# A change to a kernel

A Trainium2 kernel in raw Bass. Each change is traced through the code before it is run; then its result is given, and at the end why.

## The inputs

From the reference program:

~~~python
D_MODEL = 1024
BATCH = 1
SEQ = 256
DEPTH = 2
N_MIXERS = 2
N_CONV_LAYERS = (DEPTH + 1) // 2
N_ATTN_LAYERS = DEPTH // 2
D_FF = 2816
CONV_WIDTH = 31
DIFF_HEAD_DIM = 64
N_DIFF_HEADS = D_MODEL // (2 * DIFF_HEAD_DIM)
Q_BLOCK = 128
EPS = 1e-6
kernel_name = "hybrid_conformer_conv_diff_attn_macaron"
_drawn_inputs = setup_inputs
def setup_inputs(seed: int = 0) -> dict:
    key = jax.random.key(seed)
    ks = jax.random.split(key, 24)
    D, F, W, H, d = D_MODEL, D_FF, CONV_WIDTH, N_DIFF_HEADS, DIFF_HEAD_DIM
    NC, NA = N_CONV_LAYERS, N_ATTN_LAYERS
    nrm = lambda k, shape, s: jax.random.normal(k, shape, jnp.float32) * s
    gain = lambda k, shape: 1.0 + nrm(k, shape, 0.02)
    return {
        "x": nrm(ks[0], (BATCH, SEQ, D), 1.0),
        "ffn_norm": gain(ks[1], (DEPTH, 2, D)),
        "ffn_w_in": nrm(ks[2], (DEPTH, 2, D, 2 * F), D ** -0.5),
        "ffn_w_out": nrm(ks[3], (DEPTH, 2, F, D), F ** -0.5),
        "mix_norm": gain(ks[4], (DEPTH, D)),
        "conv_w_in": nrm(ks[5], (NC, D, 2 * D), D ** -0.5),
        "conv_b_in": nrm(ks[6], (NC, 2 * D), 0.02),
        "conv_dw": nrm(ks[7], (NC, W, D), W ** -0.5),
        "conv_dw_b": nrm(ks[8], (NC, D), 0.02),
        "conv_ln_g": gain(ks[9], (NC, D)),
        "conv_ln_b": nrm(ks[10], (NC, D), 0.02),
        "conv_w_out": nrm(ks[11], (NC, D, D), D ** -0.5),
        "conv_b_out": nrm(ks[12], (NC, D), 0.02),
        "attn_w_qkv": nrm(ks[13], (NA, D, 3 * D), D ** -0.5),
        "attn_q_norm": gain(ks[14], (NA, d)),
        "attn_k_norm": gain(ks[15], (NA, d)),
        "attn_lq1": nrm(ks[16], (NA, d), 0.1),
        "attn_lk1": nrm(ks[17], (NA, d), 0.1),
        "attn_lq2": nrm(ks[18], (NA, d), 0.1),
        "attn_lk2": nrm(ks[19], (NA, d), 0.1),
        "attn_subln_g": gain(ks[20], (NA, 2 * d)),
        "attn_w_out": nrm(ks[21], (NA, D, D), D ** -0.5),
    }
def setup_inputs(seed=0):
    import zlib
    import numpy as np
    out = dict(_drawn_inputs(seed))
    spreads = {}
    factors = {'ffn_norm': 3.373,
     'mix_norm': 2.917,
     'conv_b_in': 3.73,
     'conv_ln_g': 3.484,
     'conv_ln_b': 3.742,
     'attn_q_norm': 7.459,
     'attn_k_norm': 7.827,
     'attn_subln_g': 6.488}
    for name, (base, spread) in spreads.items():
        noise = np.random.default_rng([zlib.crc32(name.encode()), seed]).standard_normal(out[name].shape)
        drawn = base * np.exp(spread * noise) if base else spread * noise
        out[name] = __import__('jax').numpy.asarray(drawn.astype(out[name].dtype))
    for name, factor in factors.items():
        out[name] = (out[name] * factor).astype(out[name].dtype)
    return out
~~~

## The kernel

This version passes the check below. Parts that the changes do not touch are left out, as marked.

~~~python
import math
from contextlib import ExitStack
import numpy as np
import concourse.bass as bass
from concourse import mybir
ALU = mybir.AluOpType
ACT = mybir.ActivationFunctionType
F32 = mybir.dt.float32
F32R = mybir.dt.float32r
AX_X = mybir.AxisListType.X
P = 128
D = 1024
T = 256
TT = T // P
KT = D // P
F = 2816
W = 31
PAD = W - 1
# ... lines 19 to 25 left out
CH = 256
FCH = F // CH
BANK = 512
UNIT = 2048
HALF = UNIT // 2
RAW = 3
RING = 6
AHEAD = 4
PIECED = 3
WARM = 10
XT_PIECES = [1, 2, 4, 8]
FIRST_CHUNKS = 3
MIX = 7552
VK = 4
DVE_TILES = 3
PAIRS = -(-W // 2)
ROWS = W + 3
PC = 64
GROUPS = (D - VK * P) // PC
SHIFTS = 16
LAG = SHIFTS - 1
HALVES = 2 * GROUPS
HALF_COLS = SHIFTS * PC
DIAG_RING = 4
STAGES = [("ffn", 0, 0, FCH), ("conv", 0, 0, 2 * D // BANK), ("ffn", 0, 1, FCH),
# ... lines 51 to 64 left out
CONV, ATTN = 1, 4
OUT_GROUPS = [(0, 4), (4, 2), (6, 2)]
POWERS = [("turn", 0, 0), ("turn", 1, 0), ("ln", 0, 0), ("turn", 2, 0), ("turn", 3, 0), ("turn", 4, 0)] \
    + [("qk", m, t) for m in range(4) for t in range(TT)] \
    + [("out", g, t) for g in range(len(OUT_GROUPS)) for t in range(TT)] + [("turn", 5, 0)]
POWER_AT = {key: n for n, key in enumerate(POWERS)}
# ... lines 71 to 81 left out
TAPS_DONE = [DVE_TILES * W - LATE - 2, DVE_TILES * W - LATE - 1, DVE_TILES * W]
def trunk(nc, x, ffn_norm, mix_norm, conv_b_in, conv_b_out,
          attn_q_norm, attn_k_norm, attn_lq1, attn_lk1, attn_lq2, attn_lk2, attn_subln_g,
          shape_ident, x_turned, shape_dist, conv_table, conv_diags, units, out):
    with ExitStack() as ctx:
        def sb(name, shape, dt=F32):
            return ctx.enter_context(nc.sbuf_tensor(name, shape, dt))
        def sem(name):
            return ctx.enter_context(nc.semaphore(name))
# ... lines 91 to 94 left out
        xg = sb("xg", [P, TT, D])
        gain = sb("gain", [P, 2, D])
        a_hi = sb("a_hi", [P, KT, T], F32R)
        a_lo = sb("a_lo", [P, KT, T], F32R)
        h_hi = sb("h_hi", [P, 2, 2, T], F32R)
        h_lo = sb("h_lo", [P, 2, 2, T], F32R)
        hs = sb("hs", [P, 2, TT, CH])
        hid, sil = hs[:, 0, :, :], hs[:, 1, :, :]
        ident = sb("ident", [P, P])[:, :]
# ... lines 104 to 107 left out
        exponent = sb("exponent", [P, 8])
        diags = sb("diags", [P, DIAG_RING, HALF_COLS])
        mix = sb("mix", [P, MIX])
        junk = mix[:, 0:2 * BANK].rearrange("p (t n) -> p t n", t=TT)
        acc = ctx.enter_context(nc.psum_tensor("acc", [P, 4, BANK], F32))
        pg = ctx.enter_context(nc.psum_tensor("pg", [P, 2, BANK], F32))
        pt = ctx.enter_context(nc.psum_tensor("pt", [P, 2, BANK], F32))
# ... lines 115 to 121 stand in the diff
        at += GROUPS * (LAG + P)
        gain0 = mix[:, at - KT:at]
        x_and_gain = mix[:, at - KT:at + KT * T]
        cv = mix[:, at:at + KT * T].rearrange("p (k n) -> p k n", k=KT)
        at += KT * T
        cv2 = cv[:, VK:KT, :].rearrange("p k (h n) -> p (k h) n", h=2)
        table = mix[:, at:at + KT * ROWS + GROUPS]
        chan = mix[:, at:at + KT * ROWS].rearrange("p (k w) -> p k w", k=KT)
        at += KT * ROWS
        group_b = mix[:, at:at + GROUPS]
        at += GROUPS
        b_out = mix[:, at:at + D]
        at += D
        bn = mix[:, at:at + 48].rearrange("p (t a s) -> p t a s", t=2, a=4)
        at += 48
        mv = mix[:, at:at + 4].rearrange("p (t a) -> p t a", t=2)
        at += 4
        ln_v, ln_r, ln_b = mix[:, at:at + 2], mix[:, at + 2:at + 4], mix[:, at + 4:at + 6]
        at += 6
        warm = mix[:, at:at + 1]
        at += 1
        assert at <= MIX
        b_in = xg
        hT = cv[:, 0:2, :]
        xT = cv
        at = 0
        qT = mix[:, at:at + H * T].rearrange("p (h n) -> p h n", h=H)
        at += H * T
        kT = mix[:, at:at + H * T].rearrange("p (h n) -> p h n", h=H)
        at += H * T
        vv = mix[:, at:at + TT * D].rearrange("p (t n) -> p t n", t=TT)
        at += TT * D
        spread = diags.rearrange("p r n -> p (r n)")
        aT = spread[:, 0:AT_SLOTS * T].rearrange("p (s b n) -> p s b n", s=AT_SLOTS, b=TT)
        sc = spread[:, AT_SLOTS * T:(AT_SLOTS + 2 * SC_SLOTS) * T].rearrange("p (s c n) -> p s c n", s=SC_SLOTS, c=2)
        bias = hs[:, 1, :, :]
        o_sb = gain[:, 0, :].rearrange("p (t n) -> p t n", t=TT)
        small = mix[:, at:at + 448]
        at += 448
        assert at <= MIX
# ... lines 162 to 179 left out
        hi_done = sem("hi_done")
# ... lines 181 to 194 left out
        xg_ready = sem("xg_ready")
# ... lines 196 to 204 left out
        chunk_out = sem("chunk_out")
# ... lines 206 to 216 left out
        cv_taken = sem("cv_taken")
        bin_loaded = [sem("bin_loaded0"), sem("bin_loaded1")]
        sig_done = sem("sig_done")
# ... lines 220 to 222 left out
        u_placed = sem("u_placed")
        tap_done = sem("tap_done")
        product_done = sem("product_done")
        pair_summed = sem("pair_summed")
        c_turned = sem("c_turned")
        ln_b_set = sem("ln_b_set")
        ln_done = [sem(f"ln_done{j}") for j in range(KT // 2)]
        n_turned = sem("n_turned")
# ... lines 231 to 258 left out
            return c == FCH - 1 or s == 0 and c < FIRST_CHUNKS
        def out_factors(of, g, t):
            h0, count = OUT_GROUPS[g]
            return of[:, t, h0:h0 + count]
        def out_heads(of, g):
            h0, count = OUT_GROUPS[g]
# ... lines 265 to 273 stand in the diff
            return (pg[:, 1, :], pt[:, 0, :], pt[:, 1, :])[kt // 2 - 1][:, kt % 2 * T:(kt % 2 + 1) * T]
        @block.sync
        def _(sp):
            def load(n):
                if n >= RAW:
                    sp.wait_ge(lo_done, 2 * (n - RAW + 1))
# ... lines 280 to 289 left out
            def load_xt(i):
                cols = slice(KT + XT_PIECES[i - 1] * T if i else 0, KT + XT_PIECES[i] * T)
# ... lines 292 to 303 left out
            sp.dma_start(ident, shape_ident).then_inc(ident_loaded, 16)
            for n in range(PIECED, UNITS):
# ... lines 306 to 310 left out
                if n == UNIT0[CONV] + 12:
# ... lines 312 to 320 left out
        def _(pool):
            gains = [ffn_norm[0, 0], mix_norm[0], ffn_norm[0, 1], ffn_norm[1, 0], mix_norm[1], ffn_norm[1, 1]]
            def load_gain(n):
                pool.dma_start(gain[:, n % 2, :], gains[n].partition_broadcast(P)).then_inc(gain_loaded[n % 2], 16)
            def load_diags(h):
                pool.dma_start(diags[:, h, :], conv_diags[h]).then_inc(diag_loaded[h], 16)
            def sum_pair(p):
                n = min(2, W - 2 * p) * T
                pool.wait_ge(product_done, min(2 * p + 2, W))
                if p > 1:
                    pool.wait_ge(pair_summed, p - 1)
                nc.gpsimd.tensor_tensor(pair_sum[:, 0:n], pair_sum[:, 0:n], pair_at(p)[:, 0:n], ALU.add).then_inc(pair_summed, 1)
            def set_bias(h):
                if h >= 2:
                    pool.wait_ge(mx_done, 2 * h - 2)
                nc.gpsimd.tensor_scalar(bias[:, h % 2, :], dist, -2.0 ** (-8.0 * (h + 1) / H), None, ALU.mult).then_inc(bias_set, 1)
# ... lines 337 to 340 left out
            for n, (kind, a, t) in enumerate(POWERS):
                src, dst = {"turn": lambda: (msq[:, a, :], rstd[:, a, :]), "ln": lambda: (ln_v, ln_r),
                            "qk": lambda: (grp[:, t, :], grr[:, t, :]),
                            "out": lambda: (out_factors(gro, a, t), out_factors(grro, a, t))}[kind]()
                if kind == "qk" and a == t == 0:
                    pool.wait_ge(chunk_out, 2 * OUT0[ATTN])
# ... lines 347 to 349 left out
                if kind == "turn" and a == CONV:
                    for half in range(2):
                        pool.wait_ge(turned, 4 * (CONV - 1) + 2 * half + 2)
# ... lines 353 to 357 left out
                if kind == "qk" and t == 1:
                    for h in ([2], [3], [4, 5, 6, 7], [])[a]:
                        set_bias(h)
                if kind == "turn" and a == 0:
                    pool.wait_ge(hi_done, 2 * 12)
                    load_gain(1)
                    pool.wait_ge(hi_done, 2 * 14)
                    pool.dma_start(dist[:, :], shape_dist).then_inc(dist_loaded, 16)
# ... lines 366 to 376 stand in the diff
                        pool.wait_ge(hi_done, 2 * (20 + 2 * h))
                        load_diags(h)
                if kind == "turn" and a == CONV:
                    for p in range(1, PAIRS):
                        sum_pair(p)
                    pool.wait_ge(pair_summed, PAIRS - 1)
# ... lines 383 to 388 stand in the diff
                    with nc.allow_non_contiguous_dma(reason="per-feature vectors, once"):
                        for c in range(2):
                            for b, v in enumerate((attn_q_norm, attn_k_norm)):
                                pool.dma_start(gq[c * DH:(c + 1) * DH, b:b + 1],
                                               v[0].rearrange("(d a) -> d a", a=1)).then_inc(at_loaded, 16)
                        pool.dma_start(gs, attn_subln_g[0].rearrange("(d a) -> d a", a=1)).then_inc(at_loaded, 16)
                    for b, v in enumerate((attn_lq1, attn_lk1, attn_lq2, attn_lk2)):
                        pool.dma_start(lam4[:, b, :], v[0].partition_broadcast(P)).then_inc(at_loaded, 16)
        @block.tensor
        def _(pe):
            def unit_ready(n, i=0):
                pe.wait_ge(lo_done, 2 * (n + 1) + i * 2 * RING)
            def products(dst, stat_hi, stat_lo, moves, first, last, begins, ends=None, rests=None):
                for j, (m_hi, _) in enumerate(moves):
                    mm = pe.matmul(dst[j], stat_hi, m_hi, start=first, stop=False)
                    if begins and j == 0:
                        mm.then_inc(unit_begun, 1)
                for j, (_, m_lo) in enumerate(moves):
                    pe.matmul(dst[j], stat_hi, m_lo, start=False, stop=False)
                if rests is not None:
                    pe.wait_ge(s_lo_done, rests)
                for j, (m_hi, _) in enumerate(moves):
                    mm = pe.matmul(dst[j], stat_lo, m_hi, start=False, stop=last)
                    if ends is not None:
                        mm.then_inc(ends, 1)
            def first_unit(n, part, banks, hooks={}, i=0, norm=None):
# ... lines 415 to 418 left out
                if norm is not None:
                    pieces.sort(key=lambda piece: piece[1])
                for j, (k, t) in enumerate(pieces):
                    if j in hooks:
                        hooks[j]()
                    if norm is not None and k == 0:
                        pe.wait_ge(a_lo_done, 4 * norm + 2 * part + t + 1)
# ... lines 426 to 433 left out
                    products([banks[t]], a_hi[:, kt, tok], a_lo[:, kt, tok], [(hi[:, cols], lo[:, cols])],
                             kt == 0, end, j == 0, chunk_done if end else None)
            def early_unit(n, banks):
                for k in range(4):
# ... lines 438 to 443 left out
                    pe.wait_ge(hi_done if k % 2 else even_hi_done, 2 * n + k // 2 + 1)
# ... lines 445 to 482 left out
            def turn(r, half, t):
                pe.wait_ge(xg_ready, 4 * (r - 1) + 2 * half + t + 1)
                if half:
                    pe.wait_ge(a_lo_done, 4 * r + t + 1)
                for k in range(4):
                    mm = pe.transpose(pt[:, t, k * P:(k + 1) * P], xg[:, t, half * BANK + k * P:half * BANK + (k + 1) * P], ident)
# ... lines 489 to 493 left out
            def enter(s, banks):
# ... lines 495 to 498 left out
                turn(s, 0, 1)
                first_unit(UNIT0[s], 0, banks, {5: lambda: turn(s, 1, 0), 6: lambda: turn(s, 1, 1)}, norm=s)
                first_unit(UNIT0[s] + 1, 1, banks, norm=s)
            def ffn(s):
# ... lines 503 to 505 left out
                def turn_gated(c):
                    if s == c == 0:
                        pe.wait_ge(ident_loaded, 16)
                    pe.wait_ge(chunk_out, 2 * (o0 + c + 1))
                    for k in range(2):
                        for t in range(TT):
                            mm = pe.transpose(pt[:, 0, (2 * k + t) * P:(2 * k + t + 1) * P],
                                              hid[:, t, k * P:(k + 1) * P], ident)
# ... lines 514 to 519 left out
                def chunk(c, i, first):
                    if c > 1:
                        pe.wait_ge(chunk_out, 2 * (o0 + c) + i * 4)
# ... lines 523 to 538 left out
            def conv(s):
                u, c0 = UNIT0[s], CHUNK0[s]
                chunks = STAGES[s][3]
                def turn_u(c):
                    pe.wait_ge(chunk_out, 2 * (c0 + c + 1))
                    if c >= 2:
                        pe.wait_ge(u_placed, 2 * c - 2)
                    for k in range(2):
                        for t in range(TT):
                            mm = pe.transpose(pt[:, c % 2, (2 * k + t) * P:(2 * k + t + 1) * P],
                                              hid[:, t, k * P:(k + 1) * P], ident)
                    mm.then_inc(u_turned, 1)
                for c in range(chunks):
                    banks = [(acc if c % 2 else pg)[:, t, :] for t in range(TT)]
                    if c >= 2:
                        pe.wait_ge(chunk_out, 2 * (c0 + c - 1))
                    if c == 0:
                        enter(s, banks)
# ... lines 557 to 567 stand in the diff
                            pe.wait_ge(diag_loaded_again[h % DIAG_RING], 16 * (h // DIAG_RING))
                        for i in range(SHIFTS // 2):
                            b = h % 2 * (SHIFTS // 2) + i
                            mm = pe.matmul(sums(g), diags[:, h % DIAG_RING, i * P:(i + 1) * P],
                                           up2[:, g, LAG - b:LAG - b + P], start=b == 0, stop=b == SHIFTS - 1)
                        mm.then_inc(diag_used, 1)
                def turn_group(g):
                    pe.wait_ge(cv_taken, g + 1)
                    k, half = VK + g // 2, g % 2
                    at = k % 2 * P + half * PC
                    return pe.transpose(by_parity(k // 2)[:, :, at:at + PC], cv2[:, g, :], ident)
                def turn_tile(k):
                    if k < DVE_TILES:
                        pe.wait_ge(tap_done, TAPS_DONE[k | 1 if k < 2 else k])
                    else:
                        pe.wait_ge(pair_summed, PAIRS)
                    for i in range(2):
                        mm = pe.transpose(by_parity(k // 2)[:, i, k % 2 * P:(k % 2 + 1) * P],
                                          cv[:, k, :].rearrange("p (m i) -> p i m", i=2)[:, i, :], ident)
                    return mm
                pe.wait_ge(pad_zero, 2)
                taps(0)
                taps(1)
                turn_u(chunks - 1)
                taps(2)
                taps(3)
                pe.wait_ge(u_placed, KT)
                taps(4)
                taps(5)
                for g in range(3):
                    turn_group(g)
                turn_group(3).then_inc(c_turned, 1)
# ... lines 600 to 611 stand in the diff
                        for i in range(2):
                            mm = pe.transpose(norm_turn(2 * j + k)[:, i * P:(i + 1) * P],
                                              xg[:, i, (2 * j + k) * P:(2 * j + k + 1) * P], ident)
                    mm.then_inc(n_turned, 1)
                def keep_warm(count):
                    spare = w_hi[(u + 2 * chunks) % RING]
# ... lines 618 to 627 stand in the diff
                    if w == 0:
                        hooks[2] = lambda: pe.wait_ge(act_done, 2)
                        hooks[3] = lambda: norm_back(2)
                    if w == 1:
                        hooks[1] = lambda: norm_back(3)
                    second_unit(s, u + 2 * chunks + w, a_left(w), w == 0, False, hooks, by_tile=w == 0, rests=2 * w + 1)
                pe.wait_ge(s_lo_done, KT)
                second_unit(s, u + 2 * chunks + KT // 2 - 1, a_left(KT // 2 - 1), False, True)
            def attn(s):
# ... lines 637 to 642 left out
                def turn_q(m, t):
                    pe.wait_ge(qn_done, TT * m + t + 1)
                    pt_free(t)
                    for k in range(GROUP):
                        mm = pe.transpose(pt[:, t, k * P:(k + 1) * P],
                                          xg[:, 0, t * BANK + k * P:t * BANK + (k + 1) * P], ident)
# ... lines 649 to 663 left out
                def turn_p(n):
                    pe.wait_ge(pr_done, n + 1)
                    pt_free(0)
                    for b in range(n % TT + 1):
                        mm = pe.transpose(pt[:, 0, b * P:(b + 1) * P], sc[:, n % SC_SLOTS, 0, b * P:(b + 1) * P], ident)
                    mm.then_inc(p_turned, 1)
                    reads[0]["p"] = n + 1
                def values(n):
# ... lines 672 to 675 left out
                    for b in range(t + 1):
                        mm = pe.matmul(pt[:, 1, 0:P], aT[:, n % AT_SLOTS, b, :], vv[:, b, h * P:(h + 1) * P],
# ... lines 678 to 680 left out
                def turn_o(g, t):
                    pe.wait_ge(on_done, TT * g + t + 1)
                    pt_free(t)
                    for k in range(OUT_GROUPS[g][1]):
                        mm = pe.transpose(pt[:, t, k * P:(k + 1) * P], out_heads(o_sb[:, t, :], g)[:, k * P:(k + 1) * P], ident)
# ... lines 686 to 730 left out
        def _(act):
            def round_half(n, half, i=0):
                if half == 0:
                    act.wait_ge(raw_ready[n % RAW], 16 * (n // RAW + (n % RAW >= PIECED)) + i * (16 * RING // RAW))
                    if n >= RING:
                        act.wait_ge(unit_begun, n - RING + 2 + i * RING)
                cols = slice(half * HALF, (half + 1) * HALF)
                nc.scalar.copy(w_hi[n % RING][:, cols], raw[n % RAW][:, cols]).then_inc(hi_done, 1)
# ... lines 739 to 745 left out
            def turn(r, half, t):
                act.wait_ge(turned, 4 * (r - 1) + 2 * half + t + 1)
                nc.scalar.copy(a_hi[:, 4 * half:4 * half + 4, t * P:(t + 1) * P],
                               pt[:, t, :].rearrange("p (k n) -> p k n", k=4)).then_inc(a_hi_done, 1)
# ... lines 750 to 766 left out
            def ffn(s):
                f, u, c0 = FFN0[s], UNIT0[s], CHUNK0[s]
                def gate(c, i=0):
                    for t in range(TT):
                        act.wait_ge(chunk_done, 2 * (c0 + c) + t + 1 + i * 4)
# ... lines 772 to 774 left out
                def hidden(c, i=0):
                    act.wait_ge(hid_turned, FCH * f + c + 1 + i * 2)
                    nc.scalar.copy(h_hi[:, c % 2, :, :].rearrange("p k n -> p (k n)"),
                                   pt[:, 0, :] if by_tensor(s, c) else hT.rearrange("p k n -> p (k n)")).then_inc(h_hi_done, 1)
                if s == 0:
# ... lines 780 to 784 left out
                    def quarter(n, k):
                        act.wait_ge(quarter_ready[n][k], 16)
                        cols = slice(k * BANK, (k + 1) * BANK)
                        nc.scalar.copy(w_hi[n][:, cols], raw[n][:, cols]).then_inc(hi_done if k % 2 else even_hi_done, 1)
# ... lines 789 to 796 left out
                    round_half(3, 0)
                    round_half(3, 1)
# ... lines 799 to 805 left out
                act.wait_ge(power_done, POWER_AT["turn", s, 0] + 1)
# ... lines 807 to 833 left out
            def conv(s):
                u, c0 = UNIT0[s], CHUNK0[s]
                chunks = STAGES[s][3]
                def place(c):
                    act.wait_ge(u_turned, c + 1)
                    for k in (2 * c, 2 * c + 1):
                        src = pt[:, c % 2, k % 2 * T:(k % 2 + 1) * T]
                        if k < VK:
                            mm = nc.scalar.copy(up[:, k, PAD:PAD + T], src)
                        else:
                            for half in range(2):
                                for i in range(2):
                                    mm = nc.scalar.copy(up2[i * PC:(i + 1) * PC, 2 * (k - VK) + half, LAG:LAG + P],
                                                        src[half * PC:(half + 1) * PC, :].rearrange("p (m i) -> p i m", i=2)[:, i, :])
                        mm.then_inc(u_placed, 1)
# ... lines 849 to 864 stand in the diff
                            if j == 0:
                                mm = nc.scalar.activation(dst, src, ACT.Identity, bias=chan[:, DVE_TILES, W:W + 1], scale=weight)
                            else:
                                mm = nc.scalar.activation(dst, src, ACT.Copy, scale=weight)
                            mm.then_inc(product_done, 1)
                act.wait_ge(table_loaded, 16)
                enter(s)
# ... lines 872 to 892 stand in the diff
                for i in range(2):
# ... lines 894 to 901 stand in the diff
                                             ACT.Silu, bias=chan[:, kt, W + 2:W + 3], scale=chan[:, kt, W + 1:W + 2]).then_inc(done, 1)
                for kt in range(KT):
                    silu(kt)
                for w in range(1, 4):
                    tick(u + 2 * chunks + w)
            def attn(s):
                u, c0 = UNIT0[s], CHUNK0[s]
                def take(c, t):
                    act.wait_ge(chunk_done, 2 * (c0 + c) + t + 1)
# ... lines 911 to 918 left out
                    nc.scalar.activation(xg[:, 0, t * BANK:(t + 1) * BANK], src, ACT.Copy, scale=rstd[:, s, t:t + 1])
                    nc.scalar.activation(xg[:, 1, t * BANK:(t + 1) * BANK], src, ACT.Square,
                                         scale=rstd[:, s, t:t + 1]).then_inc(qkv_out, 1)
                def place_q(m, t):
# ... lines 923 to 925 left out
                    for a, dst in enumerate((qT, kT)):
                        mm = nc.scalar.activation(dst[:, PAIR * m:PAIR * (m + 1), t * P:(t + 1) * P],
                                                  pt[:, t, a * CH:(a + 1) * CH].rearrange("p (k n) -> p k n", k=PAIR), ACT.Copy,
# ... lines 929 to 937 left out
                def place_p(n):
# ... lines 939 to 942 left out
                    nc.scalar.copy(aT[:, n % AT_SLOTS, :, :].rearrange("p b n -> p (b n)")[:, 0:keys],
                                   pt[:, 0, 0:keys]).then_inc(p_placed, 1)
                def place_o(n):
# ... lines 946 to 948 left out
                    nc.scalar.activation(o_sb[:, t, k * P:(k + 1) * P], pt[:, 1, 0:P], ACT.Copy,
                                         scale=rs[:, n % 8, 0:1]).then_inc(o_placed, 1)
                def squares(g, t):
# ... lines 952 to 955 left out
                    nc.scalar.activation(out_heads(xg[:, 1, t * BANK:(t + 1) * BANK], g), out_heads(o_sb[:, t, :], g),
                                         ACT.Square).then_inc(osq_done, 1)
                def round_o(g, t):
                    h0, count = OUT_GROUPS[g]
                    act.wait_ge(on_turned, TT * g + t + 1)
                    nc.scalar.activation(a_hi[:, h0:h0 + count, t * P:(t + 1) * P],
                                         pt[:, t, 0:count * P].rearrange("p (k n) -> p k n", k=count), ACT.Copy,
                                         scale=gs).then_inc(o_hi_done, 1)
                enter(s)
                round_half(u + 5, 0)
                act.wait_ge(power_done, POWER_AT["turn", s, 0] + 1)
# ... lines 967 to 1078 left out
        def _(dve):
# ... lines 1080 to 1086 left out
            def rest_half(n, half, i=0):
                dve.wait_ge(hi_done, 2 * n + half + 1 + i * 2 * RING)
                cols = slice(half * HALF, (half + 1) * HALF)
                nc.vector.tensor_tensor(w_lo[n % RING][:, cols], raw[n % RAW][:, cols],
                                        w_hi[n % RING][:, cols].bitcast(F32), ALU.subtract).then_inc(lo_done, 1)
# ... lines 1092 to 1098 left out
            def update(r, half, t, scale):
                cols = slice(half * BANK, (half + 1) * BANK)
                dve.wait_ge(acc_done, 4 * (r - 1) + 2 * half + t + 1)
                nc.vector.scalar_tensor_tensor(out=xs[:, t, cols], in0=acc[:, 2 * t + half, :], scalar=scale,
                                               in1=xs[:, t, cols], op0=ALU.mult, op1=ALU.add).then_inc(x_ready, 1)
            def times_gain(r, half, t):
# ... lines 1105 to 1107 left out
                nc.vector.tensor_tensor(xg[:, t, cols], xs[:, t, cols], gain[:, r % 2, cols], ALU.mult).then_inc(xg_ready, 1)
            def turn_rest(r, half, t):
                dve.wait_ge(a_hi_done, 4 * r + 2 * half + t + 1)
                dst = (slice(None), slice(4 * half, 4 * half + 4), slice(t * P, (t + 1) * P))
                nc.vector.tensor_tensor(a_lo[dst], pt[:, t, :].rearrange("p (k n) -> p k n", k=4),
                                        a_hi[dst].bitcast(F32), ALU.subtract).then_inc(a_lo_done, 1)
            def token_factors(r):
                dve.wait_ge(ss_done, 4 * (r + 1))
                link(nc.vector.tensor_tensor(msq[:, r, :], ss[:, r, :, 0], ss[:, r, :, 1], ALU.add))
                nc.vector.tensor_scalar(msq[:, r, :], msq[:, r, :], 1.0 / D, EPS, ALU.mult, ALU.add).then_inc(mean_done, 1)
            def enter(s, scale):
                if s == 0:
                    def tile(kt):
# ... lines 1121 to 1123 left out
                        nc.vector.scalar_tensor_tensor(out=a_lo[:, kt, :], in0=xT[:, kt, :], scalar=gain0[:, kt:kt + 1],
                                                       in1=a_hi[:, kt, :].bitcast(F32), op0=ALU.mult, op1=ALU.subtract)                             .then_inc(a_lo_done if kt % 2 else tile_lo_done, 1)
                    def quarter(n, k):
                        if k % 2:
                            dve.wait_ge(hi_done, 2 * n + k // 2 + 1)
# ... lines 1129 to 1131 left out
                        nc.vector.tensor_tensor(w_lo[n][:, cols], raw[n][:, cols], w_hi[n][:, cols].bitcast(F32),
                                                ALU.subtract).then_inc(lo_done if k % 2 else even_lo_done, 1)
# ... lines 1134 to 1159 left out
                rest_half(n, 1)
            def ffn(s):
                f, u, c0, o0 = FFN0[s], UNIT0[s], CHUNK0[s], OUT0[s]
                def gated(c, i=0):
                    for t in range(TT):
                        dve.wait_ge(silu_done, 2 * (FCH * f + c) + t + 1 + i * 4)
                        src = pg[:, t, CH:2 * CH] if c else acc[:, 2 * t, CH:2 * CH]
                        nc.vector.scalar_tensor_tensor(out=hid[:, t, :], in0=src,
                                                       scalar=rstd[:, s, t:t + 1], in1=sil[:, t, :],
                                                       op0=ALU.mult, op1=ALU.mult).then_inc(chunk_out, 1)
                def turn_hidden(c, i=0):
                    dve.wait_ge(chunk_out, 2 * (o0 + c + 1) + i * 4)
                    for a in range(4):
                        for b in range(4):
                            mm = nc.vector.transpose(
                                hT[b * 32:(b + 1) * 32, :, :].rearrange("p k (t n) -> p k t n", t=TT)[:, :, :, a * 32:(a + 1) * 32],
                                hid[a * 32:(a + 1) * 32, :, :].rearrange("p t (k n) -> p k t n", k=2)[:, :, :, b * 32:(b + 1) * 32])
                    mm.then_inc(hid_turned, 1)
                def hidden(c, i=0):
                    dve.wait_ge(h_hi_done, FCH * f + c + 1 + i * 2)
                    nc.vector.tensor_tensor(h_lo[:, c % 2, :, :].rearrange("p k n -> p (k n)"),
                                            pt[:, 0, :] if by_tensor(s, c) else hT.rearrange("p k n -> p (k n)"),
                                            h_hi[:, c % 2, :, :].rearrange("p k n -> p (k n)").bitcast(F32),
                                            ALU.subtract).then_inc(h_lo_done, 1)
                if s:
                    tick(u + 1)
                power_ready("turn", s, 0)
# ... lines 1187 to 1217 left out
            def conv(s):
                u, c0 = UNIT0[s], CHUNK0[s]
                chunks = STAGES[s][3]
                def glu(c):
                    src = acc if c % 2 else pg
                    dve.wait_ge(bin_loaded[c * CH // BANK], 16)
                    for t in range(TT):
                        dve.wait_ge(chunk_done, 2 * (c0 + c) + t + 1)
                        nc.vector.scalar_tensor_tensor(
                            out=ab[:, t, :].rearrange("p (g n) -> p g n", g=2),
# ... lines 1228 to 1236 stand in the diff
                    return cv[:, k, :]
                def tap(k, j):
                    if j == 0:
                        dve.wait_ge(u_placed, k + 1)
                        mm = nc.vector.tensor_scalar(cv[:, k, :], up[:, k, 0:T], chan[:, k, 0:1], chan[:, k, W:W + 1],
                                                     ALU.mult, ALU.add)
                    else:
                        dve.wait_ge(tap_done, tapped[k])
                        mm = nc.vector.scalar_tensor_tensor(out=dve_sum(k, j), in0=up[:, k, j:j + T], scalar=chan[:, k, j:j + 1],
                                                            in1=dve_sum(k, j - 1), op0=ALU.mult, op1=ALU.add)
# ... lines 1247 to 1258 left out
                power_ready("turn", s, 0)
# ... lines 1260 to 1265 left out
                both(AT_CHUNK[0], AT_CHUNK[0] + 3)
                tick(u + 4)
                both(AT_CHUNK[0] + 3, AT_CHUNK[1])
                glu(2)
                both(AT_CHUNK[1], AT_CHUNK[2])
                tick(u + 5)
                glu(3)
# ... lines 1273 to 1280 stand in the diff
                        mm = nc.vector.bn_stats(bn[:, i, j, :], by_parity(j)[:, i, :])
                    return mm
                for n, j in enumerate((2, 0, 1, 3)):
                    dve.wait_ge(c_turned, n + 1)
                    mm = stats(j)
                link(mm)
                for i in range(2):
                    mm = nc.vector.bn_aggr(mv[:, i, :], bn[:, i, :, :])
                link(mm)
                nc.vector.tensor_scalar(ln_v, mv[:, :, 1], EPS, None, ALU.add).then_inc(mean_done, 1)
                power_ready("ln", 0, 0)
                nc.vector.scalar_tensor_tensor(out=ln_b, in0=mv[:, :, 0], scalar=-1.0, in1=ln_r,
                                               op0=ALU.mult, op1=ALU.mult).then_inc(ln_b_set, 1)
                def norm(j):
                    for i in range(2):
                        nc.vector.tensor_scalar(xg[:, i, j * T:(j + 1) * T], by_parity(j)[:, i, :], mv[:, i, 0:1],
                                                ln_r[:, i:i + 1], ALU.subtract, ALU.mult).then_inc(ln_done[j], 1)
                def rest(kt):
                    dve.wait_ge(s_hi_done, kt + 1)
# ... lines 1300 to 1314 stand in the diff
                link(mm)
                for w in range(3):
                    tick(u + 2 * chunks + w)
            def attn(s):
                u = UNIT0[s]
                def lambdas():
                    dve.wait_ge(at_loaded, 16 * 9)
                    link(nc.vector.tensor_scalar(gq[:, 0:1], gq[:, 0:1], DH ** -0.5, None, ALU.mult))
                    for a in range(2):
                        link(nc.vector.tensor_tensor(lprod, lam4[:, 2 * a, :], lam4[:, 2 * a + 1, :], ALU.mult))
# ... lines 1325 to 1330 left out
                def halves(a):
                    return xg[:, a, :].rearrange("p (t n) -> p t n", t=TT)
                def norm(scaled, factors, n, done):
                    g = factors.shape[-1]
                    factors = factors.rearrange("p (g a) -> p g a", a=1).to_broadcast([P, g, n])
                    scaled = scaled.rearrange("p (g d) -> p g d", d=n)
                    nc.vector.tensor_tensor(scaled, scaled, factors, ALU.mult).then_inc(done, 1)
                def mean_squares(squared, g, n, under):
                    link(nc.vector.reduce_sum(g, squared.rearrange("p (g d) -> p g d", d=n), AX_X))
                    nc.vector.tensor_scalar(g, g, under / n, under * EPS, ALU.mult, ALU.add).then_inc(mean_done, 1)
                def mean_qk(m, t):
                    dve.wait_ge(qkv_out, 2 * Q_AND_K[m] + t + 1)
                    mean_squares(halves(1)[:, t, :], grp[:, t, :], DH, 1.0)
                def norm_qk(m, t):
                    power_ready("qk", m, t)
                    norm(halves(0)[:, t, :], grr[:, t, :], DH, qn_done)
                def mean_out(g, t):
                    dve.wait_ge(osq_done, TT * g + t + 1)
                    mean_squares(out_heads(halves(1)[:, t, :], g), out_factors(gro, g, t), P, (1.0 - LAMBDA_INIT) ** -2)
                def norm_out(g, t):
                    power_ready("out", g, t)
                    norm(out_heads(o_sb[:, t, :], g), out_factors(grro, g, t), P, on_done)
# ... lines 1353 to 1364 left out
                def combined(n):
# ... lines 1366 to 1370 left out
                    link(nc.vector.tensor_scalar(f, rs[:, n % 8, 1:2], sm[:, slot, 0:1], nlam, ALU.mult, ALU.mult))
                    nc.vector.scalar_tensor_tensor(out=sc[:, slot, 0, 0:keys], in0=sc[:, slot, 1, 0:keys],
                                                   scalar=f, in1=sc[:, slot, 0, 0:keys],
                                                   op0=ALU.mult, op1=ALU.add).then_inc(pr_done, 1)
                def rest_o(g, t):
# ... lines 1376 to 1378 left out
                    nc.vector.scalar_tensor_tensor(out=a_lo[dst], in0=pt[:, t, 0:count * P].rearrange("p (k n) -> p k n", k=count),
                                                   scalar=gs, in1=a_hi[dst].bitcast(F32), op0=ALU.mult,
                                                   op1=ALU.subtract).then_inc(o_lo_done, 1)
# ... lines 1382 to 1483 left out
def weight_units(ffn_w_in, ffn_w_out, conv_w_in, conv_w_out, attn_w_qkv, attn_w_out):
    def halves(w):
# ... lines 1486 to 1492 left out
    for s, (kind, layer, which, chunks) in enumerate(STAGES):
# ... lines 1494 to 1504 left out
def conv_layouts(dw, dw_b, ln_g, ln_b):
# ... lines 1506 to 1509 left out
    taps = dw[::-1, VK * P:].reshape(W, GROUPS, PC)
# ... lines 1511 to 1533 left out
        args.append(nc.dram_tensor(name, a.shape, F32, kind="ExternalInput").ap())
# ... lines 1535 to 1537 left out
        args.append(nc.dram_tensor(name, a.shape, mybir.dt.from_np(a.dtype), kind="ExternalInput").ap())
# ... lines 1539 to 1545 left out
~~~

## The check

Each version is built for the chip and then run in the instruction-level simulator with its race detector on. The run must end, and the outputs must be finite and agree with the reference within bounds. A version can fail by a data race, a semaphore race, a deadlock, NaN or inf, wrong values, a read of memory that it has not written, or a refusal by the build. The simulator fills memory that was never written with NaN and refuses most reads of bytes that still belong to an earlier tile.

## Change 1, to the kernel above

~~~diff
--- before.py
+++ after.py
@@ -115,7 +115,6 @@
         at = 0
         ab = mix[:, at:at + TT * BANK].rearrange("p (t n) -> p t n", t=TT)
         at += TT * BANK
-        sg = sil
         up = mix[:, at:at + VK * (PAD + T)].rearrange("p (k n) -> p k n", k=VK)
         at += VK * (PAD + T)
         up2 = mix[:, at:at + GROUPS * (LAG + P)].rearrange("p (g n) -> p g n", g=GROUPS)
@@ -265,9 +264,11 @@
             return of[:, h0 % GROUP * P:(h0 % GROUP + count) * P]
         def by_parity(j):
             return (pg, pt)[j // 2][:, j % 2, :].rearrange("p (i n) -> p i n", i=2)
+        def gates(c, t):
+            return pt[:, c % 2, t * CH:(t + 1) * CH]
         pair_sum = sil.rearrange("p t n -> p (t n)")
         def pair_at(p):
-            return gain[:, 1, p % 2 * 2 * T:(p % 2 + 1) * 2 * T] if p else pair_sum
+            return gain[:, p // 2 % 2, p % 2 * 2 * T:(p % 2 + 1) * 2 * T] if p else pair_sum
         def norm_turn(kt):
             if kt < 2:
                 return acc[:, 2 + kt, 0:T]
@@ -366,11 +367,8 @@
                     pool.dma_start(table, conv_table).then_inc(table_loaded, 16)
                     pool.wait_ge(hi_done, 2 * 16)
                     pool.dma_start(b_out, conv_b_out[0].partition_broadcast(P)).then_inc(b_out_loaded, 16)
-                if kind == "turn" and a < 4 and a != CONV:
-                    if a:
-                        pool.wait_ge(xg_ready, 4 * a)
-                    else:
-                        pool.wait_ge(hi_done, 2 * 18)
+                if kind == "turn" and CONV < a < 4:
+                    pool.wait_ge(xg_ready, 4 * a)
                     load_gain(a + 2)
                 if kind == "turn" and a == 0:
                     for h in range(DIAG_RING):
@@ -383,6 +381,7 @@
                     nc.gpsimd.tensor_tensor(cv[:, DVE_TILES, :], pair_sum[:, 0:T], pair_sum[:, T:2 * T], ALU.add) \
                         .then_inc(pair_summed, 1)
                     pool.wait_ge(pair_summed, PAIRS)
+                    load_gain(a + 1)
                     load_gain(a + 2)
                 if kind == "turn" and a == CONV + 1:
                     pool.wait_ge(x_ready, 4 * (CONV + 1))
@@ -557,11 +556,11 @@
                     else:
                         first_unit(u + 2 * c, 0, banks, {4: lambda: turn_u(c - 1)})
                         first_unit(u + 2 * c + 1, 1, banks)
-                def taps(g):
+                def taps(g, halves=(0, 1)):
                     pe.wait_ge(u_placed, VK + g // 2 + 1)
                     if g >= 2:
                         pe.wait_ge(cv_taken, g - 1)
-                    for h in (2 * g, 2 * g + 1):
+                    for h in (2 * g + half for half in halves):
                         if h < DIAG_RING:
                             pe.wait_ge(diag_loaded[h], 16)
                         else:
@@ -600,12 +599,19 @@
                 taps(6)
                 turn_tile(0)
                 turn_tile(1).then_inc(c_turned, 1)
-                taps(7)
+                taps(7, (0,))
                 turn_tile(2)
                 turn_tile(3).then_inc(c_turned, 1)
-                for g in range(4, 7):
+                for g in range(4, 6):
                     turn_group(g)
+                turn_group(6)
+                taps(7, (1,))
                 turn_group(7).then_inc(c_turned, 1)
+                def norm_tile(kt):
+                    pe.wait_ge(ln_done[0], 2 * kt + 2)
+                    for i in range(2):
+                        mm = pe.transpose(norm_turn(kt)[:, i * P:(i + 1) * P], xg[:, i, kt * P:(kt + 1) * P], ident)
+                    mm.then_inc(n_turned, 1)
                 def norm_back(j):
                     pe.wait_ge(ln_done[j], 2)
                     for k in range(2):
@@ -618,10 +624,10 @@
                     for _ in range(count):
                         pe.matmul(acc[:, 1, :], spare[:, 0:P], spare[:, 0:BANK], start=True, stop=True)
                 unit_ready(u + 2 * chunks)
-                keep_warm(13)
-                norm_back(0)
+                keep_warm(11)
+                norm_tile(0)
+                norm_tile(1)
                 norm_back(1)
-                keep_warm(1)
                 for w in range(KT // 2 - 1):
                     hooks = {0: lambda w=w: pe.wait_ge(s_hi_done, 2 * w + 1),
                              1 if w == 0 else 2: lambda w=w: pe.wait_ge(s_hi_done, 2 * w + 2)}
@@ -849,16 +855,16 @@
                 def sigmoids(c):
                     for t in range(TT):
                         act.wait_ge(ab_done, 2 * c + t + 1)
-                        nc.scalar.activation(sg[:, t, :], ab[:, t, CH:2 * CH], ACT.Sigmoid).then_inc(sig_done, 1)
+                        nc.scalar.activation(gates(c, t), ab[:, t, CH:2 * CH], ACT.Sigmoid).then_inc(sig_done, 1)
                 def take(g):
                     act.wait_ge(diag_used, 2 * (g + 1))
                     nc.scalar.activation(cv2[:, g, :], sums(g), ACT.Identity, bias=group_b[:, g:g + 1]).then_inc(cv_taken, 1)
                 def products(p0, p1):
                     if p0 == 0:
-                        act.wait_ge(chunk_out, 2 * (c0 + chunks))
+                        act.wait_ge(u_placed, DVE_TILES + 1)
                     for p in range(p0, p1):
-                        if p >= 3:
-                            act.wait_ge(pair_summed, p - 2)
+                        if p >= 5:
+                            act.wait_ge(pair_summed, p - 4)
                         for j in range(2 * p, min(2 * p + 2, W)):
                             dst, src = pair_at(p)[:, j % 2 * T:(j % 2 + 1) * T], up[:, DVE_TILES, j:j + T]
                             weight = chan[:, DVE_TILES, j:j + 1]
@@ -872,21 +878,24 @@
                 for c in range(chunks):
                     if c:
                         tick(u + 2 * c, 0, lambda: place(c - 1))
+                    if c == chunks - 1:
+                        products(0, 3)
                     tick(u + 2 * c + 1)
                     if c < chunks - 1:
                         sigmoids(c)
+                products(3, 5)
                 sigmoids(chunks - 1)
-                products(0, 3)
+                products(5, 7)
                 take(0)
-                products(3, 4)
+                products(7, 8)
                 take(1)
                 place(chunks - 1)
-                products(4, 6)
+                products(8, 10)
                 for g in range(2, GROUPS):
                     take(g)
-                    products(min(3 * g, PAIRS), min(3 * g + 3, PAIRS))
-                    if g in (5, 6):
-                        round_half(u + 2 * chunks + AHEAD, g - 5)
+                    products(min(3 * g + 4, PAIRS), min(3 * g + 7, PAIRS))
+                    if g in (4, 5):
+                        round_half(u + 2 * chunks + AHEAD, g - 4)
                 nc.scalar.activation(warm, chan[:, 0, 0:1], ACT.Silu)
                 act.wait_ge(power_done, POWER_AT["ln", 0, 0] + 1)
                 act.wait_ge(ln_b_set, 1)
@@ -894,8 +903,8 @@
                     nc.scalar.activation(xg[:, i, T:2 * T], by_parity(1)[:, i, :], ACT.Identity,
                                          bias=ln_b[:, i:i + 1], scale=ln_r[:, i:i + 1]).then_inc(ln_done[1], 1)
                 def silu(kt):
-                    if kt % 2 == 0:
-                        act.wait_ge(n_turned, kt // 2 + 1)
+                    if kt < 2 or kt % 2 == 0:
+                        act.wait_ge(n_turned, kt + 1 if kt < 2 else kt // 2 + 2)
                     for dst, done in ((a_hi, s_hi_done), (cv, act_done)):
                         nc.scalar.activation(dst[:, kt, :].rearrange("p (m i) -> p i m", i=2),
                                              norm_turn(kt).rearrange("p (i m) -> p i m", i=2),
@@ -1228,9 +1237,9 @@
                             in0=src[:, t, :].rearrange("p (g n) -> p g n", g=2),
                             scalar=rstd[:, s, t:t + 1], in1=b_in[:, :, c * CH:(c + 1) * CH],
                             op0=ALU.mult, op1=ALU.add).then_inc(ab_done, 1)
+                    dve.wait_ge(sig_done, 2 * c + 2)
                     for t in range(TT):
-                        dve.wait_ge(sig_done, 2 * c + t + 1)
-                        nc.vector.tensor_tensor(hid[:, t, :], ab[:, t, 0:CH], sg[:, t, :], ALU.mult).then_inc(chunk_out, 1)
+                        nc.vector.tensor_tensor(hid[:, t, :], ab[:, t, 0:CH], gates(c, t), ALU.mult).then_inc(chunk_out, 1)
                 def dve_sum(k, j):
                     if AT_CHUNK[2] - (LATE if k == 2 else 0) <= j < W - 1:
                         return pg[:, k // 2, k % 2 * T:(k % 2 + 1) * T]
@@ -1273,8 +1282,6 @@
                 both(AT_CHUNK[2], W)
                 for j in range(W - LATE, W):
                     tap(2, j)
-                    if j in (W - 5, W - 3):
-                        rest_half(u + 6 + AHEAD, (j - W + 5) // 2)
                 assert tapped[:DVE_TILES] == TAPS_DONE
                 def stats(j):
                     for i in range(2):
@@ -1300,15 +1307,18 @@
                     dve.wait_ge(act_done, kt + 1)
                     nc.vector.tensor_tensor(a_lo[:, kt, :], cv[:, kt, :], a_hi[:, kt, :].bitcast(F32),
                                             ALU.subtract).then_inc(s_lo_done, 1)
-                norm(0)
+                for kt in range(2):
+                    for i in range(2):
+                        nc.vector.tensor_scalar(xg[:, i, kt * P:(kt + 1) * P], by_parity(0)[:, i, kt * P:(kt + 1) * P],
+                                                mv[:, i, 0:1], ln_r[:, i:i + 1], ALU.subtract, ALU.mult).then_inc(ln_done[0], 1)
                 norm(2)
                 rest(0)
                 rest(1)
                 norm(3)
                 for kt in range(2, KT):
                     rest(kt)
-                    if kt < 4:
-                        rest_half(u + 7 + AHEAD, kt % 2)
+                    if kt < 6:
+                        rest_half(u + 6 + AHEAD + (kt - 2) // 2, kt % 2)
                 dve.wait_ge(b_out_loaded, 16)
                 for t in range(TT):
                     mm = nc.vector.tensor_tensor(xs[:, t, :], xs[:, t, :], b_out, ALU.add)
~~~

### Trace

1. Hunks in order.
   - `sg = sil` goes away, and `gates(c, t)` puts the sigmoid output in PSUM bank `pt[:, c % 2]`.
   - `pair_at` becomes a four-slot ring over both halves of `gain`.
   - Pool: `load_gain(2)` moves from the `a == 0` turn to after the pair sums.
   - PE: `taps` takes `halves` and `taps(7)` is split around other transposes. `norm_tile` replaces `norm_back(0)`, and the `keep_warm` counts change.
   - ACT: `sigmoids` write `gates`. `products` start earlier with waits `u_placed` and `pair_summed, p - 4`. `round_half(u+12)` moves to g = 4, 5. The `silu` waits on `n_turned` are renumbered.
   - DVE: `glu` waits `sig_done, 2 * c + 2`. Two `rest_half` calls leave the late taps. `norm(0)` is split by tile, and the rests of units u+10 and u+11 are spread over kt = 2 to 5.

2. Operand legality of `gates`. ACT writes fp32 into PSUM. The DVE product reads `ab` from SBUF and `gates` from PSUM, so one input is in PSUM; the Trainium skill's PSUM page allows at most one for VectorE. An [P, 256] half is 1 KiB, and two halves fill one 2 KiB bank exactly.

3. Do two engines meet in bank `pt[:, c % 2]`? ACT writes t = 0 and t = 1, and DVE reads only after `dve.wait_ge(sig_done, 2 * c + 2)`, so it does not read t = 0 while ACT writes t = 1. That matters because the PSUM page counts different bytes of one bank × quadrant as a collision. PE `turn_u(c)` waits `chunk_out, 2 * (c0 + c + 1)`, which follows both DVE reads. ACT `place(c)` waits `u_turned, c + 1`.
   - c = 0: earlier `pt` users are the `turn` copies and rests. `first_unit` needs `a_lo_done`, and ACT waits on `ab_done` from a DVE that has passed them.
   - c = 2: ACT ran `place(0)` at c = 1, and DVE's taps waited on its `u_placed` before `glu(2)`, whose `ab_done` `sigmoids(2)` waits on, so bank 0 is free.
   - c = 3: `sigmoids(3)` follows `products(0, 3)`, which waited on `u_placed` 4 from `place(1)`; bank 1 is free. `turn_u(2)` uses bank 0.

4. Is `hid` overwritten while PE still reads chunk c-1? `sigmoids(c)` follows `place(c - 1)` in ACT's order, which waited on `u_turned` = c. DVE waits on `sig_done` of chunk c before writing `hid`, so the last trip (c = 3 after `place(2)`) is ordered too. `ab` is safe from the sigmoids' reads because the next chunk's write follows both sigmoids of this one.

5. Products starting early: is `sil` free? `sg` no longer lives there, so `pair_sum` is touched only by products and Pool. The removed wait `chunk_out, 2 * (c0 + chunks)` protected that alias. The new wait `u_placed, DVE_TILES + 1` = 4 is met by `place(1)`, the writer of `up[:, 3]`. The zero padding is written on left-out lines. DVE taps before `glu(2)` read the `up` padding of their own tiles with no printed pad wait, and ACT has waited on `ab_done` of chunk 2 by then. If the clearing covers all of `up`, ACT is ordered after it. This cannot be closed fully on printed text.

6. The ring. p = 1 is gain 0 high, p = 2 gain 1 low, p = 3 gain 1 high, p = 4 gain 0 low, and p = 5 returns to p = 1's slot. The wait for p = 5 is `pair_summed` 1, and `sum_pair(1)` makes it 1. p = 8 waits 4 and reuses p = 4. p = 15 (one tap, 256 columns) waits 11, which frees slot 11. Slots match the waits. `gain[:, 1]` was read by `times_gain(1)`; those four `xg_ready` feed the turns, on whose `turned` ACT waited. `gain[:, 0]` no longer holds gains[2] at this time, because that load moved.

7. Gains. Old order on `gain_loaded[0]`: 2 then 4; new order: 2, then 4 at a = 2 after `xg_ready` 8. On `[1]`: 1, 3, 5 as before. `load_gain(2)` follows `pair_summed, PAIRS` = 16 (15 sums plus the final add), so every product write and Pool read has ended. The dropped `hi_done, 2 * 18` wait is followed by `hi_done, 2 * 20` in the diag loop. `times_gain(2)` comes after the conv stage.

8. Does the reordered ACT stream deadlock? The product calls cover 0–3, 3–5, 5–7, 7–8, 8–10, then g = 2: 10–13, g = 3: 13–16. Each pair appears once. p < 5 has no Pool wait. `products(5, 7)` needs sums 1 and 2, whose products are issued. `take(3)` needs `diag_used` 8. `turn_tile(3)` needs all pairs, finished after g = 3, before `take(7)`.

9. `taps(7, (0,))` runs h = 14 with `start` at b = 0; h = 15 resumes at b = 8 with `stop` at 15. Between them PE writes `by_parity(1)` = pg bank 1 and groups 4 to 6 in pt bank 1. Could one clear the open group's bits? `sums` is defined on left-out lines. It cannot share pt bank 1, where group transposes wait for taps already taken, without the stage failing on its own data; pg carries `dve_sum`. `acc` is what remains, and no transpose in the gap touches it. `turn_group(6)` waits `cv_taken` 7: `take(6)` needs `diag_used` 14, met after h = 13. `take(7)` needs 16, after the second half, and only `turn_group(7)` waits on it.

10. `norm_tile`: DVE increments `ln_done[0]` in the order kt 0 (two), kt 1 (two); the waits are 2 and 4. `n_turned` becomes 1, 2, then `norm_back(1)` 3, `(2)` 4, `(3)` 5. `silu` waits: kt 0→1, 1→2, 2→3, 4→4, 6→5. They agree. Tiles go to acc banks 2 and 3, so `silu(0)` reading bank 2 meets PE in bank 3. Columns `kt * P` of both `by_parity(0)` and `xg` match.

11. Weight units, u = start of conv. `round_half(u+12)` needs its load, which waits `lo_done, 2 * (u + 10)`, that is unit u+9, rested at `tick(u + 5)` by the `AHEAD` pattern. `unit_begun` must be u+8, reached in the first projection. If SP's hidden diag reloads stand in front of that load, the last slot reuse needs `diag_used` 12, taps(5), which needs `cv_taken` 4, given by `take(3)` before g = 4.
    DVE: kt = 2, 3 rest u+10; kt = 4, 5 rest u+11. Unit u+10 is used at w = 2. `silu(2)` and `silu(3)` need only `norm_back(1)`, issued before. `rest(4)` needs `norm_back(2)` from w = 0, and `rest(6)` the w = 1 hook. Unit u+11 already waits for `s_lo_done` KT. No cycle appears, and load(u+13) waits for the later rest without anything earlier needing it.

12. Weighing: the riskiest new access is the sigmoid in the `pt` bank that PE and DVE share, closed by `sig_done, 2 * c + 2`, by `chunk_out` in `turn_u`, and by the waits on `place`'s `u_placed` before the reuse. The residue is the hidden pad clearing and the hidden `sums` bank. No fault was found on the printed lines, so the forecast is a pass.

Verdict before the run: it passes the check (chance of passing: 82 in 100).

### Result

The version passed the check.

## Why change 1 passed

A near version failed with a data race:

~~~text
PsumBankConflict: PSUM bank conflict (core 0): PE WRITE(pt) and the earlier DVE READ(pt) both use PSUM bank 7, partitions 0-31, and nothing orders them: the earlier instruction is DVE instruction #379 and engine PE is only synchronized with DVE instructions through #371.
Prior Instruction I-6179 : DVE BNStats out=[dt.float32@mix_set+6712:[[7568, 128], [1, 6]]] in=[dt.float32@pt_set+768:[[1024, 128], [1, 192]]] 
[cut]
~~~

From that version to this one:

~~~diff
--- before.py
+++ after.py
@@ -36,5 +36,5 @@
 XT_PIECES = [1, 2, 4, 8]
 FIRST_CHUNKS = 3
-MIX = 7568
+MIX = 7552
 VK = 4
 DVE_TILES = 3
@@ -132,6 +132,6 @@
         b_out = mix[:, at:at + D]
         at += D
-        bn = mix[:, at:at + 60].rearrange("p (t a s) -> p t a s", t=2, a=5)
-        at += 60
+        bn = mix[:, at:at + 48].rearrange("p (t a s) -> p t a s", t=2, a=4)
+        at += 48
         mv = mix[:, at:at + 4].rearrange("p (t a) -> p t a", t=2)
         at += 4
@@ -605,5 +605,5 @@
                 for g in range(4, 6):
                     turn_group(g)
-                turn_group(6).then_inc(c_turned, 1)
+                turn_group(6)
                 taps(7, (1,))
                 turn_group(7).then_inc(c_turned, 1)
@@ -1284,11 +1284,11 @@
                     tap(2, j)
                 assert tapped[:DVE_TILES] == TAPS_DONE
-                def stats(piece, j, c0, c1):
+                def stats(j):
                     for i in range(2):
-                        mm = nc.vector.bn_stats(bn[:, i, piece, :], by_parity(j)[:, i, c0:c1])
+                        mm = nc.vector.bn_stats(bn[:, i, j, :], by_parity(j)[:, i, :])
                     return mm
-                for n, (j, c0, c1) in enumerate(((2, 0, T), (0, 0, T), (1, 0, T), (3, 0, T - PC), (3, T - PC, T))):
+                for n, j in enumerate((2, 0, 1, 3)):
                     dve.wait_ge(c_turned, n + 1)
-                    mm = stats(n, j, c0, c1)
+                    mm = stats(j)
                 link(mm)
                 for i in range(2):
~~~

The change splits `taps(7)` so that PE does work between `turn_group(6)` and `turn_group(7)`. All four of groups 4 to 7 go to `by_parity(3)`, which is `pt[:, 1, :]`. The easiest break is DVE reading that bank in the gap.

Here `turn_group(6)` carries no increment. `c_turned` reaches 1 at group 3, 2 at tile 1, 3 at tile 3 and 4 only at `turn_group(7).then_inc(c_turned, 1)`. `stats(j)` runs over `(2, 0, 1, 3)` with `dve.wait_ge(c_turned, n + 1)`, so `by_parity(3)` is read only after the last of these four group writes.

The near version put `then_inc(c_turned, 1)` on `turn_group(6)` and read columns 0 to T - PC = 192 at once. The message shows that BNStats: offset 768 is 512 + 256, the `i` = 1 half, count 192. Nothing made PE wait for it. The PE write to bank 7 is likely `turn_group(7)`. Its 64 columns per half are disjoint from the 192 read, but the rule, in the message and on the Trainium skill's PSUM page, goes by bank and partitions, not bytes. On a chip that page gives a `PSUM_COLLISION` and mostly wrong data for the reader if the two accesses happen at the same time (not run).

The trace in hindsight. The forecast was right. Steps 3, 8 and 10 recount correctly: the `gates` bank order, pairs 10 to 13 and 13 to 16, and `n_turned` waits of 1, 2, 3, 4, 5.

Step 9 is nearest to the near version's fault. It placed groups 4 to 6 in pt bank 1 and asked about the open accumulation group, but did not ask when DVE's `stats` reads that bank, nor count `c_turned` to 4. So a real risk was left unclosed, and step 12 named the sigmoid bank instead.

Step 5 rested on unseen pad clearing, step 9 on the unseen `sums` bank, and step 11 on the unseen `tick` and SP load order. The pass settles these doubts for the simulator only.

To carry over. When PE transposes into one PSUM bank are split around other work, count the semaphore to the last write into that bank and check that no other engine reads any columns of it earlier without PE waiting for that read, since disjoint columns in the same bank and partitions still conflict.
